# A change to a kernel

A Trainium2 kernel in raw Bass. Each change is traced through the code before it is run; then its result is given, and at the end why.

## The inputs

From the reference program:

~~~python
D_MODEL = 1024
BATCH = 1
SEQ = 256
DEPTH = 2
D_FF = 2816
FFN_RESID = 0.5
EPS = 1e-6
GM_WIDTH = 512
GM_GROUPS = 4
GM_GROUP_DIM = GM_WIDTH // GM_GROUPS
GM_CHUNK = 128
MLA_HEADS = 8
MLA_Q_RANK = 384
MLA_KV_RANK = 256
MLA_NOPE = 64
MLA_ROPE = 32
MLA_QK_DIM = MLA_NOPE + MLA_ROPE
MLA_V = 64
MLA_WIDTH = MLA_HEADS * MLA_V
ROPE_THETA = 10000.0
Q_BLOCK = 128
SSD_HEADS = 8
SSD_HEAD_DIM = 64
SSD_INNER = SSD_HEADS * SSD_HEAD_DIM
SSD_GROUPS = 2
SSD_STATE = 128
SSD_CONV = 4
SSD_CHUNK = 128
SSD_CONV_DIM = SSD_INNER + 2 * SSD_GROUPS * SSD_STATE
N_BRANCH = 3
BRANCH_WIDTH = 512
IN_WIDTHS = (2 * GM_WIDTH, MLA_Q_RANK, MLA_KV_RANK, MLA_ROPE, SSD_INNER, SSD_CONV_DIM, SSD_HEADS, N_BRANCH * D_MODEL)
IN_COLS = sum(IN_WIDTHS)
IN_OFFSETS = tuple(int(v) for v in np.cumsum(IN_WIDTHS)[:-1])
GRID_W = 64
CTX_LEN = 256
N_MIXERS = 4
MIX_RET, MIX_NAT, MIX_POOL, MIX_SWA = 0, 1, 2, 3
N_RET = len(range(MIX_RET, DEPTH, N_MIXERS))
NEG_INF = -1e30
ROPE_BASE = 10000.0
def setup_inputs(seed=0):
    out = dict(first_inputs(seed))
    for name, value in second_inputs(seed + 1).items():
        if name != "x":
            out[name + "_2"] = value
    return out
def setup_inputs(seed=0):
    import zlib
    import numpy as np
    out = dict(_drawn_inputs(seed))
    spreads = {}
    factors = {'gm_v_norm': 7.884,
     'mla_q_norm': 8.0,
     'mla_kv_norm': 6.185,
     'mla_q_gain': 8.0,
     'mla_k_gain': 8.0,
     'ssd_conv_b': 3.112,
     'b_mod_2': 6.347,
     'norm_g_2': 8.0,
     'ret_gn_g_2': 8.0,
     'nat_rpb_2': 64.0,
     'final_norm_g_2': 8.63}
    for name, (base, spread) in spreads.items():
        noise = np.random.default_rng([zlib.crc32(name.encode()), seed]).standard_normal(out[name].shape)
        drawn = base * np.exp(spread * noise) if base else spread * noise
        out[name] = jnp.asarray(drawn.astype(out[name].dtype))
    for name, factor in factors.items():
        out[name] = (out[name] * factor).astype(out[name].dtype)
    return out
~~~

## The kernel

This version passes the check below. Parts that the changes do not touch are left out, as marked.

~~~python
from contextlib import ExitStack
import concourse.bass as bass
from concourse import mybir
F32 = mybir.dt.float32
F32R = mybir.dt.float32r
I32 = mybir.dt.int32
ALU = mybir.AluOpType
ACT = mybir.ActivationFunctionType
AX = mybir.AxisListType.X
P = 128
D = 1024
KD = D // P
SEQ = 256
DEPTH = 2
# ... lines 15 to 29 left out
NRAW = 3
# ... lines 31 to 37 left out
NEXT_PART = {5: ((("nw", 0), 0), 0), 7: ((("nw", 0), 0), 1), 9: ((("nw", 1), 0), 0), 11: ((("nw", 1), 0), 1)}
KEEP_BUSY = {("mx", 0): (0, 8, 0), ("mx", 1): (0, 8, 0), ("f2", 0): (0, 10, 0), ("f2", 1): (0, 10, 0), ("f1", 1): (0, 8, 0),
             ("g1", 0): (0, 0, 10), ("r",): (0, 6, 10), ("g2", 0): (0, 0, 10), ("g1", 1): (0, 6, 10), ("n",): (0, 6, 10),
# ... lines 41 to 48 stand in the diff
    if name in (("f1", 0), ("last",)) or t != last_tile(name):
        return (("dve", 0, 512), ("act", 512, 512))
    return (("dve", 0, 256), ("dve", 256, 256), ("dve", 512, 256), ("act", 768, 256))
def scaled_part(name, t, k):
    return [c <= k * P < c + n for _, c, n in scaled_by(name, t)].index(True)
# ... lines 54 to 65 left out
C_IDENT, C_U, C_CAUSAL, C_ONES, C_NAT, C_FREQ, C_FLIP, C_END = (
    0, 128, 256, 384, 512, 576, 592, 720)
R_COS, R_SIN, R_DIST, R_END = 0, 256, 512, 1024
TWO_PI = 6.283185307179586
TP1, TP2 = 6.28125, 0.0019350051879882812
# ... lines 71 to 77 stand in the diff
            "lows_kept": "glow ulow", "probs": "pr npr", "probs_kept": "npT", "attended_hi": "yna", "scan": "cv dte expE expc st wexp", "squares": "ssa xn qkq"},
    "dve": {"parameters": "cols_copied angles lgx lg ctx_ready modc", "columns_hi": "xhv", "columns_lo": "xT yT ral rvl", "attended_lo": "yn",
# ... lines 80 to 86 stand in the diff
        for kind, stages in kinds.items() for stage in stages.split()}
class Ledger:
# ... lines 89 to 93 left out
    def sem(self, name):
        if name not in self.sems:
            self.sems[name] = self.ctx.enter_context(self.nc.semaphore(name))
        return self.sems[name]
# ... lines 98 to 111 left out
    def inc(self, stage, *key, also=(), frees=None):
        name = f"{self.name}_{KIND.get((self.name, stage), stage)}"
        n = self.l.count[name] = self.l.count.get(name, 0) + 1
        for event in ((stage, *key), *also):
            self.l.events[event] = (name, n)
        if frees is not None:
            self.l.freed[frees] = (name, n)
        return self.l.sem(name), 1
    def at(self, *event):
        return self.l.value(event)
# ... lines 122 to 124 left out
    def add(self, key, src, kt, n, by_columns=False):
# ... lines 126 to 135 left out
class Modulation:
    def __init__(self, slabs, w):
        self.halves, self.loads, self.steps, self.sums, self.rows, self.turns, self.columns = [], {}, {}, {}, {}, {}, {}
        for name, parts in MOD_PARTS.items():
            first, base = slabs.index[name, "gate", 0], len(self.halves)
            point = [mod_point(name, len(parts), i) for i in range(KD * len(parts))]
            for i, at in enumerate(point):
# ... lines 143 to 151 left out
                if k == KD - 1:
                    late = (1, 2, 3, 4) if name[0][0] == "g" else (2, 3, 5, 6)
# ... lines 154 to 157 left out
    def rows(m, k0, kt, c0, n):
        return m[k0 * P:(k0 + kt) * P, c0:c0 + n].rearrange("(k p) n -> p k n", p=P)
# ... lines 160 to 168 left out
        for half in range(2):
# ... lines 170 to 173 left out
        for half in range(2):
            s.add((("cq", l), half), rows(m, 4 * half, 4, CQ, 384), 4, 384)
        for half in range(2):
# ... lines 177 to 203 left out
        for half in range(2):
# ... lines 205 to 225 left out
    for half in range(2):
# ... lines 227 to 230 left out
def build(nc, w, consts, out, known):
    slabs = plan(w)
    mods = Modulation(slabs, w)
    with ExitStack() as ctx:
        L = Ledger(nc, ctx, known)
# ... lines 236 to 248 left out
        cst = place("cst", [P, C_FLIP])
        X = place("X", [P, 4, D])
        cols = place("cols", [P, 4, P])
        modc = place("modc", [P, DEPTH, 72, 2])
        scc = place("scc", [P, KD, 2])
        small = place("small", [P, 256])
        cs16 = place("cs16", [P, 2, 2, 16])
        aff = place("aff", [P, KD, 2])
# ... lines 257 to 263 left out
        KB = 1024
# ... lines 265 to 269 left out
        def arena(name, shape, off, dt=F32):
            t = nc.alloc_sbuf_tensor_at(name, list(shape), dt, offset=A0 + off)
            return t
        xn = arena("xn", [P, 4, D], 0)
        junk_v = arena("junk_v", [P, 512], -4 * KB)
        junk_a = arena("junk_a", [P, 512], -2 * KB)
        rowt = arena("rowt", [P, 4, P], 24 * KB)
        hh = arena("hh", [P, KF * 512], 0, F32R)
        hl = arena("hl", [P, KF * 512], 44 * KB, F32R)
        sg = arena("sg", [P, 2, 512], 88 * KB)
        us = arena("us", [P, 2, 512], 66 * KB)
        glow, ulow = arena("glow", [P, 512], 70 * KB), arena("ulow", [P, 512], 22 * KB)
        mraw = [arena(f"mraw{i}", [P, 2, D], (28 + 8 * i) * KB) for i in range(2)]
        macc = [arena(f"macc{i}", [P, 2, D], (72 + 8 * i) * KB) for i in range(2)]
# ... lines 284 to 289 stand in the diff
        xr = barena("xr", [P, 8, 259], 0)
        cv = barena("cv", [P, 8, 256], 9 * KB)
        xs = barena("xs", [P, 2, 512], 17 * KB)
# ... lines 293 to 301 left out
        cq = barena("cq", [P, 2, 384], 45 * KB)
        ckv = barena("ckv", [P, 2, 296], 48 * KB)
        wT = barena("wT", [P, 4, P], 51 * KB)
        ws = barena("ws", [P, 4, P], 53 * KB)
        merged = barena("merged", [P, 2, D], 55 * KB)
# ... lines 307 to 312 stand in the diff
        ckTh = barena("ckTh", [P, 2, 256], 23 * KB, F32R)
        ckTl = barena("ckTl", [P, 2, 256], 25 * KB, F32R)
        qk = barena("qk", [P, 2, 16, QK], 91 * KB)
# ... lines 316 to 334 left out
        Y = arena("Y", [P, 4, D], 54 * KB)
# ... lines 336 to 344 left out
        nt = arena("nt", [P, 512], 72 * KB)
# ... lines 346 to 350 left out
        ident = cst[:, C_IDENT:C_IDENT + P]
        upper = cst[:, C_U:C_U + P]
        ones = cst[:, C_ONES:C_ONES + P]
# ... lines 354 to 358 left out
        def unit(*key):
            return bank[L.known.bank_of[key]] if L.known else bank[0]
# ... lines 361 to 392 left out
        def stripe(t, n, l):
            return t[:, l, n * 512:(n + 1) * 512]
        def mirrored(a):
            return a.rearrange("p (a c) -> p a c", c=64)[:, :, ::-1]
        def view(tile, key):
            _, _, kt, n, _ = slabs.items[slabs.index[key]]
            return tile[:, 0:kt * n].rearrange("p (k n) -> p k n", n=n)
        def part_views(key, part):
            i = slabs.part_index[key, part]
            _, _, k0, kt, c0, n = slabs.parts[i]
# ... lines 403 to 415 left out
        def _(sp):
            e = Signals(L, "sp")
            def slab_range(a, b):
                for s in range(a, b):
                    key, src, _, _, _ = slabs.items[s]
                    if s >= NRAW:
                        old, _, _, _, parts = slabs.items[s - NRAW]
                        sp.wait_ge(*e.at("hi", old, parts - 1))
                        sp.wait_ge(*e.at("lo", old, parts - 1))
                    c0 = 0
                    for piece in pieces_of(src):
                        n = piece.shape[2]
                        sp.dma_start(view(raw[s % NRAW], key)[:, :, c0:c0 + n], piece).then_inc(landed[s % NRAW], 16)
                        c0 += n
                    for q in mods.loads.get(s, ()):
                        name, n, part = mods.halves[q]
                        if q >= 2:
                            sp.wait_ge(*e.at("mod_read", q - 2))
# ... lines 434 to 444 stand in the diff
            sp.dma_start(cst[:, P:C_FLIP], consts["cst"][:, P:C_FLIP]).then_inc(L.sem("cst_landed"), 16)
            slab_range(NRAW, slabs.index[("g", 0, 1, 1), 0])
            sp.dma_start(X[:, 2:4, :], w["ctx_2"][0].rearrange("(t p) n -> p t n", p=P)).then_inc(L.sem("ctx_landed"), 16)
            slab_range(slabs.index[("g", 0, 1, 1), 0], len(slabs.items))
            for t in range(2):
                for i, c in enumerate(OUT):
                    sp.wait_ge(*e.at("out_row", t, i))
                    sp.dma_start(out[0, t * P:(t + 1) * P, c], fo[:, t, c]).then_inc(L.sem("out_written"), 16)
            sp.wait_ge(L.sem("out_written"), 64)
# ... lines 454 to 456 left out
        def _(pe):
            e = Signals(L, "pe")
            def new(*key, ring="all"):
                u = RINGS[ring][L.units[ring] % len(RINGS[ring])]
                L.units[ring] += 1
                L.bank_of[key] = u
                if u in L.held:
                    pe.wait_ge(*L.reader_of(L.held[u]))
                L.held[u] = key
                return bank[u]
# ... lines 467 to 495 left out
            def feature_major_arriving(key, T, units, xh, xl, norm, ring):
                w = {0: split_ready(key, 0)}
                held = [new(*u, ring=ring) for u in units]
                for k in range(KD):
# ... lines 500 to 510 left out
                    for mc in range(2):
# ... lines 512 to 514 left out
                        if k == KD - 1:
                            also = [("used", key, mc)]
# ... lines 517 to 593 left out
            def rows_by_tile(keys, name, ps, xh, xl, k0, total, ring="all", ahead_of_tile=lambda t: None):
                tiles = sorted(ps)
                for t in tiles:
# ... lines 597 to 600 left out
                    for key in keys:
                        for part in range(slabs.items[slabs.index[key]][4]):
# ... lines 603 to 611 left out
                            if k == total:
                                m.then_inc(*e.inc(*name, t, also=used))
                            elif used:
                                m.then_inc(*e.inc("used", key, part))
            def token_major(keys, name, tiles, xh, xl, by_tile=0, ring="all", norm=None, ahead_of_tile=lambda t: None):
                ps = dict.fromkeys(tiles)
                total = sum(slabs.items[slabs.index[k]][2] for k in keys)
                k0 = 0
                for key in keys[:len(keys) - by_tile]:
# ... lines 621 to 627 stand in the diff
                else:
                    groups = (order[:-1], order[-1:]) if name in BEHIND_DOWN else (order,)
# ... lines 630 to 663 left out
            def ffn(name, T):
# ... lines 665 to 668 left out
                for g in range(GROUPS):
                    for half, part in enumerate(("gate", "up")):
                        if g == 9 and half == 1 and name in GATES_OF:
                            gate_row(GATES_OF[name])
                        first = name if g + half == 0 else None
                        if T == 256:
                            feature_pairs((name, part, g), (part, name, g), first)
                        else:
# ... lines 677 to 682 stand in the diff
                ring = "downs" if T == 256 else "all"
                for n in range(2):
# ... lines 685 to 691 left out
            def turn_parameters():
                pe.wait_ge(L.sem("cst_landed"), 16)
                pe.wait_ge(L.sem("params_landed"), L.all_params())
                pe.wait_ge(L.sem("norms_landed"), 16 * (GAIN_LOADS - 1))
                ps = new("cols", ring="params")
                for i in (1, 2, 3, 0):
# ... lines 698 to 709 stand in the diff
                    token_major([((name, l), 0), ((name, l), 1)], units, range(2), *xT[256], norm=norm, ring=ring)
                def gate_banks(br, n):
                    return {t: new("gp", l, br, n, t, ring="long" if br else "all") for t in range(2)}
# ... lines 713 to 778 left out
                        m.then_inc(*e.inc("op", l, h))
                turn_in(nm, 256)
# ... lines 781 to 786 stand in the diff
                    if i == 1:
                        turn_y(("cq", l), cq, 3, 256, ("cqn", l))
                        turn_y(("ck", l), ckv, 2, 256, ("ckn", l))
                project("z", ("zp", l))
                pe.wait_ge(*e.at("yT", ("cq", l), 2))
# ... lines 792 to 795 left out
                for k in range(2):
                    wh, wl = split_ready(("kv", l), k)
                    for n, t in ps:
                        m = mm3(ps[n, t][:, :], ckTh[:, k, t * P:(t + 1) * P], ckTl[:, k, t * P:(t + 1) * P],
                                wh[:, 0, n * 512:(n + 1) * 512], wl[:, 0, n * 512:(n + 1) * 512], k == 0, k == 1)
                        if k == 1:
                            also = [("used", ("kv", l), 1)] if n + t == 2 else []
# ... lines 803 to 1032 left out
        def first_slab(until, name):
            if name in FIRST:
                until(slabs.part_index[FIRST[name], 1])
# ... lines 1036 to 1049 left out
        def _(act):
            e = Signals(L, "act")
            split = [0]
            def until(s):
                while split[0] <= min(s, len(slabs.parts) - 1):
# ... lines 1055 to 1059 left out
                    src, hi, _ = part_views(key, part)
# ... lines 1061 to 1066 left out
            def squares(name, t, n):
                if n and squared_last(name, t):
                    return
                act.wait_ge(*e.at("X", name, t, n))
                if squared:
                    act.wait_ge(*e.at(*squared[-1]))
                squared.append(("ssa", name, t, n))
                A(junk_a[:, :], stripe(X, n, t), ACT.Square, scale=D ** -0.5,
                  accum_out=small[:, 4 * n + t:4 * n + t + 1]).then_inc(*e.inc("ssa", name, t, n))
# ... lines 1076 to 1079 left out
            def norm(name, T):
                def scaled(t):
                    act.wait_ge(*e.at("rstd", name, t))
                    if name == ("last",):
                        act.wait_ge(*e.at("by_gain", t))
                        A(fo[:, t, OUT[1]], fo[:, t, OUT[1]], ACT.Copy, scale=small[:, 8 + t:9 + t])\
                            .then_inc(*e.inc("out_row", t, 1))
                        return
                    for i, (engine, c, n) in enumerate(scaled_by(name, t)):
                        if engine == "act":
                            A(xn[:, t, c:c + n], X[:, t, c:c + n], ACT.Copy, scale=small[:, 8 + t:9 + t])\
                                .then_inc(*e.inc("xn", name, t, i))
                order, scales = tile_order(name, T), []
                if name == ("g2", 0):
# ... lines 1094 to 1098 left out
                    squares(name, 3, 1)
                    scaled(2)
# ... lines 1101 to 1110 stand in the diff
                        act.wait_ge(*e.at("used", (("f2", 1), "down", 1, 3), 1))
                    if scales and name in BEHIND_DOWN:
# ... lines 1113 to 1120 left out
            def turned(name, T, gain, bias):
                xTh = xT[T][0]
                act.wait_ge(*e.at("aff", name))
                if not bias:
                    for k in range(KD):
# ... lines 1126 to 1131 stand in the diff
                    for who in range(T // 256):
                        m = A(xn[:, 2 * who:2 * who + 2, k * P:(k + 1) * P],
                              unit("turn", name, k)[:, 256 * who:256 * who + 256].rearrange("p (t c) -> p t c", c=P),
                              ACT.Identity, scale=gain(k, who), bias=bias(k, who))
                    m.then_inc(*e.inc("xv", name, k, frees=("turn", name, k)))
            def turned_y(name, chunks, T, dst, gain=None):
                per = 512 // T
                for u in range((chunks + per - 1) // per):
                    act.wait_ge(*e.at("ty", name, u))
# ... lines 1141 to 1166 left out
            def short_hidden(name):
                def high(g):
                    act.wait_ge(*e.at("ht", name, g, 0))
                    A(hh[:, g * 512:g * 512 + 512], us[:, g % 2, :], ACT.Copy).then_inc(*e.inc("hhi", name, g, 0))
                for g in range(GROUPS):
# ... lines 1172 to 1175 left out
                    low_half(glow, "gate", name, g, "glow", "gsum")
                    behind(until, (name, "gate", g))
# ... lines 1178 to 1184 stand in the diff
                    behind(until, (name, "up", g))
                high(GROUPS - 1)
# ... lines 1187 to 1222 left out
            def parameters(g):
# ... lines 1224 to 1230 left out
                elif g == 4:
                    act.wait_ge(*e.at("lgx"))
                    A(lgs[:, 1, :], lgs[:, 1, :], ACT.Exp).then_inc(*e.inc("lge"))
                    act.wait_ge(L.sem("small_landed"), L.all_smalls())
# ... lines 1235 to 1239 left out
            def mixers(l):
                nm = ("mx", l)
                norm(nm, 256)
# ... lines 1243 to 1259 stand in the diff
                    if i == 0:
                        act.wait_ge(*e.at("xr0", l))
                    A(xr[:, 2 * i:2 * i + 2, 3:259], unit("xbc", l, i)[:, :].rearrange("p (m t) -> p m t", m=2),
                             ACT.Copy).then_inc(*e.inc("xr", l, i, frees=("xbc", l, i)))
# ... lines 1264 to 1269 left out
                for ch in range(6):
                    act.wait_ge(*e.at("conv", l, ch // 2))
                    A(cv[:, ch, :], cv[:, ch, :], ACT.Silu, bias=col(1, CVB + 8 * l + ch))
# ... lines 1273 to 1279 stand in the diff
                m.then_inc(*e.inc("cv", l))
                for n in range(2):
# ... lines 1282 to 1299 left out
                for n in (1, 0):
                    ahead(until, (("uv", l, n), 0))
                    squares_of(1 - n)
                    ahead(until, (("uv", l, n), 1))
# ... lines 1304 to 1310 stand in the diff
                act.wait_ge(*e.at("bt", l))
                A(btok[:, :, :], unit("bt", l)[:, 0:256].rearrange("p (g n) -> p g n", g=2), ACT.Copy).then_inc(*e.inc("btok", l, frees=("bt", l)))
                def sigmoids(br, n):
                    for t in range(2):
# ... lines 1315 to 1321 stand in the diff
                        attention(step + part, (("g", l, br, n), part // 2), part % 2)
                def scan_exps(c):
# ... lines 1324 to 1327 left out
                def head_turned(h):
                    act.wait_ge(*e.at("qkt", l, h))
                    A(qkT[h % 3][0:QK, :], unit("qkt", l, h)[0:QK, :], ACT.Copy).then_inc(*e.inc("qkT", l, h, frees=("qkt", l, h)))
# ... lines 1331 to 1544 left out
        def _(dve):
            e = Signals(L, "dve")
            chained = [0]
            def link(ins):
                chained[0] += 1
                ins.then_inc(L.sem("dve_chain"), 1)
                dve.wait_ge(L.sem("dve_chain"), chained[0])
# ... lines 1552 to 1559 left out
            V = nc.vector
            TT, TS, STT = V.tensor_tensor, V.tensor_scalar, V.scalar_tensor_tensor
# ... lines 1562 to 1565 left out
            def rstd(name, src, n, width):
                rstd_asked(name, src, n, width)
                dve.wait_ge(*e.at("rstd", name))
            def squares(name, t, n):
                dve.wait_ge(*e.at("X", name, t, n))
                a = stripe(X, n, t)
                link(V.tensor_tensor_reduce(junk_v[:, :], a, a, 1.0 / D, 0.0, ALU.mult, ALU.add,
                                            small[:, 4 * n + t:4 * n + t + 1]))
# ... lines 1574 to 1586 left out
            def mean_square(name, t):
                if squared_last(name, t):
                    return
                if squared_on_act(name, t):
                    dve.wait_ge(*e.at("ssa", name, t, 1))
                STT(small[:, t:t + 1], small[:, t:t + 1], EPS, small[:, 4 + t:5 + t], ALU.add, ALU.add)\
                    .then_inc(*e.inc("ms", name, t))
            def context_squares():
                nm = ("g1", 0)
# ... lines 1596 to 1603 left out
            def norm(name, T, rows=None, tiles=4):
                def scaled(t):
                    if t % 2 and (name, t) != (("g1", 0), 3) and name not in (("g2", 0), ("f1", 0)):
                        mean_square(name, t)
                    dve.wait_ge(*e.at("rstd", name, t))
                    for i, (engine, c, n) in enumerate(scaled_by(name, t)):
                        if engine == "dve":
                            TS(xn[:, t, c:c + n], X[:, t, c:c + n], small[:, 8 + t:9 + t], None, ALU.mult)\
                                .then_inc(*e.inc("xn", name, t, i))
                order, scales = tile_order(name, T), []
                if name == ("g2", 0):
# ... lines 1615 to 1624 left out
                    total(name, 3)
                    scaled(2)
# ... lines 1627 to 1641 stand in the diff
                        src, hi, _ = part_views(key, part)
                        V.tensor_copy(hi, src).then_inc(*e.inc("hi", key, part))
                    dve.wait_ge(*e.at("cols_copied", "first"))
                    return
                for t in order:
                    if name == ("g1", 0) and t == 2:
                        dve.wait_ge(*e.at("used", (("f2", 1), "down", 1, 3), 1))
# ... lines 1649 to 1665 left out
            def turned(name, T, gain, bias):
                xTh, xTl = xT[T]
                if bias:
                    def low(k):
                        dve.wait_ge(*e.at("xhv", name, k))
                        TT(tc(xTl, k), xn[:, 0:T // P, k * P:(k + 1) * P], tc(xTh, k).bitcast(F32), ALU.subtract)\
                            .then_inc(*e.inc("xT", name, k))
                    tc = lambda x, k: x[:, k, :].rearrange("p (t c) -> p t c", c=P)
                    for k in range(KD):
                        dve.wait_ge(*e.at("xv", name, k))
                        V.tensor_copy(tc(xTh, k), xn[:, 0:T // P, k * P:(k + 1) * P]).then_inc(*e.inc("xhv", name, k))
                        if k != 1:
                            low(max(k - 1, 0))
                    low(KD - 1)
                    first_slab(until, name)
                    return
                for k in range(KD):
# ... lines 1683 to 1690 stand in the diff
                    dve.wait_ge(*e.at("ty", name, u))
                    ps = unit("ty", name, u)
                    if gain is None:
# ... lines 1694 to 1696 left out
                        m.then_inc(*e.inc("yT", name, u, frees=("ty", name, u)))
# ... lines 1698 to 1752 left out
            def gate_columns(l):
# ... lines 1754 to 1758 left out
                m.then_inc(*e.inc("gcol", l))
            def summed(dst, low, part, name, g, kept, stage):
                dve.wait_ge(*e.at(kept, name, g))
                if stage == "usum" and g >= 2:
                    dve.wait_ge(*e.at("hidden", name, g - 2, 0))
                TT(dst.rearrange("p (m t) -> p m t", m=2), halves_of(part, name, g)[0],
# ... lines 1765 to 1770 stand in the diff
                    TT(hl[:, o:o + 512], us[:, g % 2, :], hh[:, o:o + 512].bitcast(F32), ALU.subtract)\
# ... lines 1772 to 1783 stand in the diff
                    mod_half(name, 2 * g + 1, 0)
                    summed(us[:, g % 2, :], ulow, "up", name, g, "ulow", "usum")
                    dve.wait_ge(*e.at("usum", name, g))
                    dve.wait_ge(*e.at("sg", name, g, 0))
                    TT(us[:, g % 2, :], us[:, g % 2, :], sg[:, g % 2, :], ALU.mult).then_inc(*e.inc("ht", name, g, 0))
# ... lines 1789 to 1791 left out
            def ffn(name, T, l=0, j=0, whos=(), nxt=None):
# ... lines 1793 to 1815 left out
                    if g == 8 and name in GATES_OF:
                        gate_columns(GATES_OF[name])
# ... lines 1818 to 1825 stand in the diff
                        TT(sg[:, t % 2, :], ps[:, :], stripe(gb, n, t // 2), ALU.mult)\
                            .then_inc(*e.inc("sgg", name, n, t, frees=("down", name, n, t)))
                        dve.wait_ge(*e.at("sgg", name, n, t))
                        TT(stripe(X, n, t), sg[:, t % 2, :], stripe(X, n, t), ALU.add)\
                            .then_inc(*e.inc("X", nxt, t, n))
# ... lines 1831 to 1842 left out
            def columns(i):
                dve.wait_ge(*e.at("cols"))
                also = [("aff", (n, l)) for n in ("f1", "mx", "f2") for l in range(DEPTH)][1:] if i == 0 else []
                first = 16 if i == 0 else 0
                V.tensor_copy(cols[:, i, first:ROWS[i]], unit("cols")[:, i * P + first:i * P + ROWS[i]])\
# ... lines 1848 to 1902 left out
            def mixers(l, rows):
                nm = ("mx", l)
# ... lines 1905 to 1910 left out
                def rank_norm(name, a, n, s):
                    for t in range(2):
                        dve.wait_ge(*e.at({"cq": "cq", "ck": "ckv"}[name], l, t))
                        link(sumsq(small[:, s + t:s + t + 1], a[:, t, 0:n], junk512[:, 0:n]))
                    rstd((name, l), small[:, s:s + 2], 2, n)
                    for t in range(2):
                        TS(a[:, t, 0:n], a[:, t, 0:n], small[:, s + 2 + t:s + 3 + t], None, ALU.mult).then_inc(*e.inc(name + "n", l, t))
                def steps_in():
                    for t in range(2):
                        m = TT(small[:, 16 + 8 * t:24 + 8 * t], ckv[:, t, 288:296], dtb[:, 0, l, :], ALU.add)
                    link(m)
                    link(TS(dte, dtv, -1.0, None, ALU.mult))
# ... lines 1923 to 1928 stand in the diff
                            src = xr[:, ch, tap:tap + 256]
                            if tap == 0:
# ... lines 1931 to 2090 left out
                def gate(br, n, step, between=lambda part: None):
                    for part in range(4):
                        attention(step + part, (("g", l, br, n), part // 2), part % 2)
                        between(part)
# ... lines 2095 to 2100 stand in the diff
                steps_in()
                ahead(until, ("xbc", l, 0))
# ... lines 2103 to 2180 left out
                def rows(t, n=1):
                    dve.wait_ge(*e.at("wop", l, n, t))
                    TT(stripe(X, n, t), unit("wop", l, n, t)[:, :], stripe(X, n, t), ALU.add)\
                        .then_inc(*e.inc("X", ("f2", l), t, n, frees=("wop", l, n, t)))
# ... lines 2185 to 2277 left out
            def rows(t, n=1):
                if n == 1 and t < 2:
                    row(3, t, n)
                    dve.wait_ge(*e.at("Y", 3, n, t))
                    TT(stripe(Y, n, t), stripe(Y, n, t), stripe(gbm, n, t // 2), ALU.mult).then_inc(*e.inc("Yg", 3, n, t))
                    dve.wait_ge(*e.at("Yg", 3, n, t))
                    gated(t, n, "X", ("g2", 0))
                    return
                dve.wait_ge(*e.at("rwp", 3, n, t))
                dve.wait_ge(*e.at("X3", "r", t, n))
                TT(stripe(Y, n, t), unit("rwp", 3, n, t)[:, :], stripe(gbm, n, t // 2), ALU.mult)\
                    .then_inc(*e.inc("Yg", 3, n, t, frees=("rwp", 3, n, t)))
                dve.wait_ge(*e.at("Yg", 3, n, t))
                gated(t, n, "X", ("g2", 0))
# ... lines 2292 to 2345 left out
                        m = V.tensor_reduce(small[:, o + s:o + s + 1], unit("nsp", i, s)[:, 256:512], AX, ALU.max)
# ... lines 2347 to 2380 left out
            def rows(t, n=1):
                dve.wait_ge(*e.at("nwp", n, t))
                dve.wait_ge(*e.at("gb", ("n",)))
                if n or t:
                    dve.wait_ge(*e.at("X", ("g2", 1), (t + 1) % 2, n if t else 0))
                TT(nt[:, :], unit("nwp", n, t)[:, :], stripe(gbn, n, 0), ALU.mult).then_inc(*e.inc("nt", n, t, frees=("nwp", n, t)))
                dve.wait_ge(*e.at("nt", n, t))
                TT(stripe(X, n, t), stripe(X, n, t), nt[:, :], ALU.add).then_inc(*e.inc("X", ("g2", 1), t, n))
# ... lines 2389 to 2418 left out
                nc.gpsimd.tensor_tensor(dst, src, minus_half.to_broadcast([P, n]), ALU.pow).then_inc(*e.inc("rstd", name))
# ... lines 2420 to 2498 left out
                nc.gpsimd.tensor_tensor(y, y, stripe(gbm, n, t // 2), ALU.mult).then_inc(*e.inc("Yg", 2, n, t))
                pool.wait_ge(*e.at("Yg", 2, n, t))
                nc.gpsimd.tensor_tensor(x, x, y, ALU.add).then_inc(*e.inc("X3", "r", t, n))
# ... lines 2502 to 2542 left out
    cst = np.zeros((P, C_END), np.float32)
# ... lines 2544 to 2549 left out
    first = np.clip(c - 8, 0, 48)
# ... lines 2551 to 2578 left out
        consts = {name: dram(f"const_{name}_dram") for name in tables}
        out = nc.dram_tensor("out_dram", (1, SEQ, D), F32, kind="ExternalOutput").ap()
        return nc, build(nc, w, consts, out, known)
    _, ledger = written(None)
    nc, _ = written(ledger)
    r = _run(nc, [arrays], core_ids=[0])
    return r.results[0]["out_dram"]
~~~

## The check

Each version is built for the chip and then run in the instruction-level simulator with its race detector on. The run must end, and the outputs must be finite and agree with the reference within bounds. A version can fail by a data race, a semaphore race, a deadlock, NaN or inf, wrong values, a read of memory that it has not written, or a refusal by the build. The simulator fills memory that was never written with NaN and refuses most reads of bytes that still belong to an earlier tile.

## Change 1, to the kernel above

~~~diff
--- before.py
+++ after.py
@@ -41,8 +41,11 @@
              ("g2", 1): (14, 6, 0), ("f1", 0): (8, 2, 0)}
 def squared_on_act(name, t):
     return t % 2 == 1 or name == ("g2", 0)
+LATE = {("f1", 0): (0, 1), ("f1", 1): (1,), ("f2", 0): (1,), ("f2", 1): (1,), ("mx", 0): (1,), ("mx", 1): (1,)}
+def late(name, t):
+    return t in LATE.get(name, ())
 def squared_last(name, t):
-    return name != ("f1", 0) and t == last_tile(name)
+    return name not in LATE and name != ("f1", 0) and t == last_tile(name)
 def last_tile(name):
     return 3 if NEXT_T[name] == 512 else 1
 def scaled_by(name, t):
@@ -71,7 +74,7 @@
 TP3 = TWO_PI - TP1 - TP2
 KINDS = {
     "pe": {"projected": "xbc dtp zp uvp cqp ckvp gp bp qp kvp wop rqp rkp rvp rgp rwp nqp nkp nvp nwp",
-           "turned": "turn ty xst bt wst qkt cols modtp", "scores": "sc rap", "probs_turned": "ptp nptp", "neighbour_scores": "nsp",
+           "factors": "frow", "turned": "turn ty xst bt wst qkt cols modtp", "scores": "sc rap", "probs_turned": "ptp nptp", "neighbour_scores": "nsp",
            "attended": "op nop rop", "scan_sums": "csb csp cbp spp", "scan_out": "yd stp yo"},
     "act": {"projection_kept": "xr z uv cq ckv xs btok q kv rqc rkc rv rg Y0 nq nk nv gate_rows",
             "columns_hi": "xv xh yh qkT pT rah", "gate_row": "grow", "parameters": "sincos lge alog scc_half scc", "mod_rows": "modrow",
@@ -80,7 +83,7 @@
             "scan_in": "dtr dtn conv daU csc dec wlog rope", "scan_weights": "diff_half cbm MT xdd ra",
             "scan_rows": "yd_in yo_in yc gvn cqn ckn ya qkr rn ry",
             "merged": "merged mtmp", "attention_max": "nmax nnm", "probs_scaled": "nps", "attended": "yb_head",
-            "residual": "X X3 sgg nt Y Yg", "mean_square": "ms half_ms", "gate_cols": "gcol", "norm_cols": "aff wT", "sums_kept": "gsum usum"},
+            "residual": "X X3 sgg nt Y Yg", "mean_square": "ms half_ms", "gate_cols": "gcol", "norm_cols": "aff wT", "factors": "fcol factor half_factor gscaled", "sums_kept": "gsum usum"},
     "pool": {"rstd": "rstd", "three_heads": "Yg X3", "padding": "xr0", "keys_rope": "kpe", "bias": "nbias"},
 }
 KIND = {(engine, stage): kind for engine, kinds in KINDS.items()
@@ -284,6 +287,7 @@
         modrow = vgain
         gcol = vgain[:, 0:48]
         grow = vgain[0:48, P:2 * P]
+        factor = arena("factor", [P, 256], -8 * KB)
         gb = nc.alloc_sbuf_tensor_at("gb", [P, 2, D], F32, offset=A0 - 16 * KB)
         def barena(name, shape, off, dt=F32):
             return nc.alloc_sbuf_tensor_at(name, list(shape), dt, offset=B0 + off)
@@ -307,6 +311,7 @@
         gates = [barena("gates01", [P, 2, D], 63 * KB)] * 2 + [barena("gates2", [P, 2, D], 9 * KB)]
         ytT = [(barena(f"yth{i}", [P, 4, 256], 71 * KB + 8 * i * KB, F32R),
                 barena(f"ytl{i}", [P, 4, 256], 75 * KB + 8 * i * KB, F32R)) for i in range(2)]
+        mx_factor = barena("mx_factor", [P, P], 33 * KB)
         tmp = barena("tmp", [P, 2, 512], 87 * KB)
         cqTh = barena("cqTh", [P, 3, 256], 17 * KB, F32R)
         cqTl = barena("cqTl", [P, 3, 256], 20 * KB, F32R)
@@ -434,11 +439,11 @@
                         if name not in (("f1", 0), ("f1", 1), ("g1", 0)) and n < 2:
                             sp.wait_ge(*e.at("turn", name, KD - 1))
                         sp.dma_start(mraw[q % 2][:, :, :], part).then_inc(mod_landed[q % 2], 16)
+            sp.dma_start(cst[:, 0:P], consts["cst"][:, 0:P]).then_inc(L.sem("ident_landed"), 16)
             for t in range(2):
                 sp.dma_start(X[:, t, :], w["x"][0, t * P:(t + 1) * P, :]).then_inc(L.sem(f"x{t}_landed"), 16)
                 for n in range(2):
                     L.events["X", ("f1", 0), t, n] = (f"x{t}_landed", 16)
-            sp.dma_start(cst[:, 0:P], consts["cst"][:, 0:P]).then_inc(L.sem("ident_landed"), 16)
             dst, src = next(row_loads())
             sp.dma_start(dst, src).then_inc(L.sem("gains_landed"), 16)
             slab_range(0, NRAW)
@@ -621,7 +626,42 @@
                     k0 = rows_by(key, name, ps, xh, xl, k0, total, norm=norm, ring=ring)
                 if by_tile:
                     rows_by_tile(keys[len(keys) - by_tile:], name, ps, xh, xl, k0, total, ring, ahead_of_tile)
+            def turn_late(name):
+                ps = {}
+                def turned(t, k):
+                    if k not in ps:
+                        ps[k] = new("turn", name, k, ring="turns")
+                    if late(name, t):
+                        pe.wait_ge(*e.at("X", name, t, k // 4))
+                    else:
+                        pe.wait_ge(*e.at("xn", name, t, scaled_part(name, t, k)))
+                    m = pe.transpose(ps[k][:, t * P:(t + 1) * P], (X if late(name, t) else xn)[:, t, k * P:(k + 1) * P], ident)
+                    if t == 1:
+                        m.then_inc(*e.inc("turn", name, k))
+                if name == ("f1", 0):
+                    for t in range(2):
+                        for k in range(KD):
+                            turned(t, k)
+                    pe.wait_ge(L.sem("gains_landed"), 16)
+                    m = pe.transpose(ps[0][:, 256:272], rowt[0:16, 0, :], ident[0:16, 0:16])
+                    m.then_inc(*e.inc("first_cols"))
+                    return
+                for k in range(4):
+                    for t in range(2):
+                        turned(t, k)
+                for t in range(2):
+                    for k in range(4, KD):
+                        turned(t, k)
+            def row_of_factors(name):
+                ps = new("frow", name, ring="mods")
+                for t in LATE[name]:
+                    pe.wait_ge(*e.at("fcol", name, t))
+                    m = pe.matmul(ps[:, t * P:(t + 1) * P], xn[:, 1, t * P:(t + 1) * P], ident, start=True, stop=True)
+                m.then_inc(*e.inc("frow", name))
             def turn_in(name, T):
+                if name in LATE:
+                    turn_late(name)
+                    return
                 order, ps = tile_order(name, T), []
                 if name == ("g1", 0):
                     groups = order[:2], order[2:3], order[3:]
@@ -677,6 +717,8 @@
                             feature_major((name, part, g), T, [(part, name, g, i) for i in range(2)], *xT[T], norm=first)
                         if name == ("f1", 0) and g + half == 0:
                             turn_parameters()
+                        if name in LATE and g + half == 0:
+                            row_of_factors(name)
                         mod_sums(name, 2 * g + half, T)
                 hv = (hh[:, 0:KF * T].rearrange("p (k t) -> p k t", t=T),
                       hl[:, 0:KF * T].rearrange("p (k t) -> p k t", t=T))
@@ -698,12 +740,6 @@
                     m = pe.transpose(ps[:, i * P:i * P + ROWS[i]], rowt[0:ROWS[i], i, :], ident[0:ROWS[i], 0:ROWS[i]])
                 m.then_inc(*e.inc("cols"))
             pe.wait_ge(L.sem("ident_landed"), 16)
-            first_columns = new("first_cols")
-            for _ in range(12):
-                pe.transpose(first_columns[:, P:2 * P], ident, ident)
-            pe.wait_ge(L.sem("gains_landed"), 16)
-            m = pe.transpose(first_columns[:, 0:16], rowt[0:16, 0, :], ident[0:16, 0:16])
-            m.then_inc(*e.inc("first_cols"))
             def mixers(l):
                 nm = ("mx", l)
                 def project(name, units, norm=None, ring="all"):
@@ -781,6 +817,7 @@
                 L.units["pairs"] = 0
                 project("cq", ("cqp", l), nm, ring="pairs")
                 project("ckv", ("ckvp", l), ring="pairs")
+                row_of_factors(nm)
                 L.units["all"] = 4
                 for i in range(4):
                     feature_major(("xbc", l, i), 256, [("xbc", l, i)], *xT[256])
@@ -1101,10 +1138,12 @@
                     first_slab(until, name)
                     scaled(3)
                     return
-                if name == ("f1", 0):
-                    squares(name, 1, 1)
-                    for t in order:
-                        scaled(t)
+                if name in LATE:
+                    if name == ("f1", 0):
+                        squares(name, 1, 1)
+                        return
+                    scaled(0)
+                    first_slab(until, name)
                     return
                 for t in order:
                     if name == ("g1", 0) and t == 2:
@@ -1126,6 +1165,8 @@
                         act.wait_ge(*e.at("turn", name, k))
                         A(xTh[:, k, :], unit("turn", name, k)[:, 0:256], ACT.Copy, scale=gain(k, 0))\
                             .then_inc(*e.inc("xh", name, k))
+                    if name != ("f1", 0):
+                        squares(name, 1, 1)
                     return
                 for k in range(KD):
                     act.wait_ge(*e.at("turn", name, k))
@@ -1178,7 +1219,7 @@
                     if name == ("f1", 0):
                         parameters(g)
                     ahead(until, (name, "up", g))
-                    act.wait_ge(*e.at("gsum", name, g))
+                    act.wait_ge(*e.at("gscaled" if name in LATE else "gsum", name, g))
                     A(sg[:, g % 2, :], sg[:, g % 2, :], ACT.Silu).then_inc(*e.inc("sg", name, g, 0))
                     mod_rows(name, 2 * g + 1)
                     low_half(ulow, "up", name, g, "ulow", "usum")
@@ -1243,17 +1284,21 @@
                 turned(nm, 256, gain1(NORMX + 8 * l), None)
                 def after(key, part):
                     until(slabs.part_index[key, part] + NSPLIT)
+                def late_factor(t):
+                    return small[:, 9:10] if t else 1.0
                 def both(name):
                     for half in range(2):
                         ahead(until, ((name, l), half))
                 both("cq")
                 for t in range(2):
                     act.wait_ge(*e.at("cqp", l, t))
-                    A(cq[:, t, :], unit("cqp", l, t)[:, 0:384], ACT.Copy).then_inc(*e.inc("cq", l, t, frees=("cqp", l, t)))
+                    if t:
+                        act.wait_ge(*e.at("rstd", nm, t))
+                    A(cq[:, t, :], unit("cqp", l, t)[:, 0:384], ACT.Copy, scale=late_factor(t)).then_inc(*e.inc("cq", l, t, frees=("cqp", l, t)))
                 both("ckv")
                 for t in range(2):
                     act.wait_ge(*e.at("ckvp", l, t))
-                    A(ckv[:, t, :], unit("ckvp", l, t)[:, 0:296], ACT.Copy).then_inc(*e.inc("ckv", l, t, frees=("ckvp", l, t)))
+                    A(ckv[:, t, :], unit("ckvp", l, t)[:, 0:296], ACT.Copy, scale=late_factor(t)).then_inc(*e.inc("ckv", l, t, frees=("ckvp", l, t)))
                 for i in range(4):
                     ahead(until, ("xbc", l, i))
                     act.wait_ge(*e.at("xbc", l, i))
@@ -1273,7 +1318,7 @@
                 ahead(until, (("z", l), 1))
                 for t in range(2):
                     act.wait_ge(*e.at("zp", l, t))
-                    A(z[:, t, :], unit("zp", l, t)[:, :], ACT.Silu).then_inc(*e.inc("z", l, t, frees=("zp", l, t)))
+                    A(z[:, t, :], unit("zp", l, t)[:, :], ACT.Silu, scale=late_factor(t)).then_inc(*e.inc("z", l, t, frees=("zp", l, t)))
                 for ch in range(6, 8):
                     act.wait_ge(*e.at("conv", l, 3))
                     m = A(cv[:, ch, :], cv[:, ch, :], ACT.Silu, bias=col(1, CVB + 8 * l + ch))
@@ -1304,7 +1349,7 @@
                     for t in range(2):
                         act.wait_ge(*e.at("uvp", l, n, t))
                         dst = gv if n else gu
-                        A(dst[:, t, :], unit("uvp", l, n, t)[:, :], ACT.Gelu).then_inc(*e.inc("uv", l, n, t, frees=("uvp", l, n, t)))
+                        A(dst[:, t, :], unit("uvp", l, n, t)[:, :], ACT.Gelu, scale=late_factor(t)).then_inc(*e.inc("uv", l, n, t, frees=("uvp", l, n, t)))
                 for t in range(2):
                     act.wait_ge(*e.at("xst", l, t))
                     A(xs[:, t, :], unit("xst", l, t)[:, :], ACT.Copy).then_inc(*e.inc("xs", l, t, frees=("xst", l, t)))
@@ -1315,7 +1360,7 @@
                         act.wait_ge(*e.at("gp", l, br, n, t))
                         if br == 1:
                             act.wait_ge(*e.at("merged", l, 0, n, t))
-                        A(stripe(gates[br], n, t), unit("gp", l, br, n, t)[:, :], ACT.Sigmoid)\
+                        A(stripe(gates[br], n, t), unit("gp", l, br, n, t)[:, :], ACT.Sigmoid, scale=late_factor(t))\
                             .then_inc(*e.inc("gate_rows", l, br, n, t, frees=("gp", l, br, n, t)))
                 def gate(br, n, step):
                     for part in range(4):
@@ -1627,15 +1672,20 @@
                     scaled(3)
                     first_slab(until, name)
                     return
+                if name in LATE and name != ("f1", 0):
+                    rows(0)
+                    squares(name, 0, 1)
+                    mean_square(name, 0)
+                    scaled(0)
+                    rows(1)
+                    return
                 if name == ("f1", 0):
                     squares(name, 0, 1)
                     for t in order:
                         mean_square(name, t)
                     dve.wait_ge(*e.at("first_cols"))
-                    V.tensor_copy(cols[:, 0, 0:16], unit("first_cols")[:, 0:16])\
-                        .then_inc(*e.inc("cols_copied", "first", also=[("aff", name)], frees=("first_cols",)))
-                    for t in order:
-                        scaled(t)
+                    V.tensor_copy(cols[:, 0, 0:16], unit("turn", name, 0)[:, 256:272])\
+                        .then_inc(*e.inc("cols_copied", "first", also=[("aff", name)]))
                     key = slabs.items[0][0]
                     dve.wait_ge(*arrival(key))
                     for part in range(2):
@@ -1683,8 +1733,23 @@
                     dve.wait_ge(*e.at("xh", name, k))
                     STT(xTl[:, k, :], unit("turn", name, k)[:, 0:256], gain(k, 0), xTh[:, k, :].bitcast(F32),
                         ALU.mult, ALU.subtract).then_inc(*e.inc("xT", name, k, frees=("turn", name, k)))
-                    if k == (1 if name[0] == "mx" else KD - 1):
+                    if k == 1 and name[0] == "mx":
                         first_slab(until, name)
+                if name != ("f1", 0):
+                    mean_square(name, 1)
+                if name[0] != "mx":
+                    first_slab(until, name)
+            def factor_columns(name):
+                for t in LATE[name]:
+                    dve.wait_ge(*e.at("rstd", name, t))
+                    if name[0] != "mx":
+                        TS(small[:, 60 + t:61 + t], small[:, 8 + t:9 + t], 0.5, None, ALU.mult).then_inc(*e.inc("half_factor", name, t))
+                    TS(xn[:, 1, t * P:(t + 1) * P], ones, small[:, 8 + t:9 + t], None, ALU.mult).then_inc(*e.inc("fcol", name, t))
+            def factor_row(name, dst):
+                t = LATE[name][0]
+                dve.wait_ge(*e.at("frow", name))
+                V.tensor_copy(dst[:, :], unit("frow", name)[:, t * P:2 * P]).then_inc(*e.inc("factor", name, frees=("frow", name)))
+                dve.wait_ge(*e.at("factor", name))
             def turned_y(name, chunks, T, dsth, dstl, gain=None):
                 per = 512 // T
                 for u in range((chunks + per - 1) // per):
@@ -1765,6 +1830,11 @@
                    low.rearrange("p (m t) -> p m t", m=2), ALU.add).then_inc(*e.inc(stage, name, g))
                 L.freed[(part, name, g, 0)] = L.events[(stage, name, g)]
             def short_hidden(name):
+                def scaled_gate(g):
+                    n = P * len(LATE[name])
+                    v = sg[:, g % 2, :].rearrange("p (m t) -> p m t", m=2)[:, :, 256 - n:256]
+                    dve.wait_ge(*e.at("gsum", name, g))
+                    TT(v, v, factor[:, 0:n].unsqueeze(1).to_broadcast([P, 2, n]), ALU.mult).then_inc(*e.inc("gscaled", name, g))
                 def low(g):
                     dve.wait_ge(*e.at("hhi", name, g, 0))
                     o = g * 512
@@ -1772,12 +1842,18 @@
                         .then_inc(*e.inc("hidden", name, g, 0))
                 for g in range(GROUPS):
                     ahead(until, (name, "gate", g))
+                    if g == 0 and name in LATE:
+                        factor_columns(name)
                     if name == ("f1", 0):
                         parameters(g)
                     mod_half(name, 2 * g, 0)
                     if g:
                         low(g - 1)
                     summed(sg[:, g % 2, :], glow, "gate", name, g, "glow", "gsum")
+                    if name in LATE:
+                        if g == 0:
+                            factor_row(name, factor[:, 0:P * len(LATE[name])])
+                        scaled_gate(g)
                     behind(until, (name, "gate", g))
                     mod_half(name, 2 * g, 1)
                     ahead(until, (name, "up", g))
@@ -1818,8 +1894,10 @@
                 def rows(t, n=1):
                     dve.wait_ge(*e.at("down", name, n, t))
                     ps = unit("down", name, n, t)
+                    if late(name, t):
+                        dve.wait_ge(*e.at("half_factor", name, t))
                     if not whos:
-                        STT(stripe(X, n, t), ps[:, :], 0.5, stripe(X, n, t), ALU.mult, ALU.add)\
+                        STT(stripe(X, n, t), ps[:, :], small[:, 60 + t:61 + t] if late(name, t) else 0.5, stripe(X, n, t), ALU.mult, ALU.add)\
                             .then_inc(*e.inc("X", nxt, t, n, frees=("down", name, n, t)))
                     else:
                         dve.wait_ge(*e.at("gb", name))
@@ -1923,6 +2001,10 @@
                     TT(dte, dte, dtv, ALU.min).then_inc(*e.inc("dtn", l))
                 def convolution(i):
                     dve.wait_ge(*e.at("xr", l, i))
+                    if i == 0:
+                        factor_row(nm, mx_factor)
+                    v = xr[:, 2 * i:2 * i + 2, 3 + P:3 + 256]
+                    link(TT(v, v, mx_factor[:, :].unsqueeze(1).to_broadcast([P, 2, P]), ALU.mult))
                     for tap in range(4):
                         for ch in (2 * i, 2 * i + 1):
                             wc = col(1, CVW + 32 * l + 8 * tap + ch)
@@ -2095,6 +2177,7 @@
                 ahead(until, (("cq", l), 0))
                 ahead(until, (("cq", l), 1))
                 ahead(until, (("ckv", l), 0))
+                factor_columns(nm)
                 rank_norm("cq", cq, 384, 208)
                 ahead(until, (("ckv", l), 1))
                 rank_norm("ck", ckv, 256, 212)
~~~

### Trace

1. The diff, hunk by hunk.
 - `LATE`/`late` are added, and `squared_last` is false for the six names.
 - Stages `frow`, `fcol`, `factor`, `half_factor`, `gscaled` enter `KINDS`.
 - `factor` [128,256] goes at A0-8 KiB, `mx_factor` [128,128] at B0+33 KiB.
 - SP loads the identity before `x`.
 - PE gains `turn_late` and `row_of_factors` (ring `mods`), called after the first gate of an ffn and after `ckv` in the mixers; the `first_cols` warm-up and bank are removed.
 - ACT `norm` is shortened, `squares(name, 1, 1)` moves behind the `xh` loop, SiLU waits on `gscaled`, and the mixer evacuations take `scale=late_factor(t)`.
 - DVE `norm` is shortened, `first_cols` is read from the turn bank, and `mean_square(name, 1)` is moved. It gains `factor_columns`, `factor_row`, `scaled_gate`, a scaled down product and a scaled `xr`.

2. Algebra of the ffn. Is every late token normalised exactly once per path? Tile 1 enters `xT` as raw X times gain. The gate is multiplied by `factor` before SiLU. The up product stays unscaled, and its missing rstd appears in `small[:, 60+t]` = 0.5*rstd in `rows`. The down product is linear per token, so hidden is silu(r*gate)*up and r*0.5 completes it. For ("f1",0), n = 256 and v is columns 0:256; for the others n = 128 and v is 128:256. The widths agree.

3. Algebra of the mixers. Consumers of `xT` are `cq`, `ckv` (296 = 256+32+8, so rope key and dt are included), `z`, `uv`, the gates and `xbc`. The first five get `scale=small[:, 9:10]` for t=1. `xbc` gets `v = xr[:, 2i:2i+2, 131:259]`, tokens 128 to 255 after the three pad columns, in `convolution(i)`, before the taps and behind a `link`. Silu, Gelu and Sigmoid apply scale first, as the Trainium skill's ScalarE page gives func(scale*in+bias). Nothing printed is missed.

4. Factor row. `fcol` writes `xn[:, 1, t*128:...]` = ones*rstd per partition. The matmul gives out[m,n] = sum over p of r[p]*ident[p,n] = r[n], the same on every partition. `factor_row` copies `[:, t*P:2*P]`: 256 columns for f1,0 and 128 otherwise, matching its destinations. Two `start=True` products in one bank use disjoint columns and nothing accumulates.

5. Who else holds `xn[:, 1, 0:256]`, arena bytes 4 to 5 KiB? `hh` group g lies at 2g KiB, so group 2 lies on it. `high(2)` waits on `ht` 2, which DVE issues after `factor_row` has waited on `frow`. The PE read is therefore finished. Groups 0 and 1 cover `xn[:, 0]`, whose transposes precede the gate product. In the other direction, `fcol` waits on rstd 1, hence on X tile 1, hence on the last down product that reads `hh`. Closed.

6. Does `scaled(0)` overwrite `hh` rows 0 to 4 KiB while down t=1 still reads? It follows `rows(0)`, whose event is the tile-0 product of n=1. Only the last keys are taken tile by tile; earlier keys were issued before. Matmuls complete in program order, per the Trainium skill's TensorE page. Exactly which keys those are is on an unprinted line; low k chunks belong to the first key.

7. First turn of f1,0. Eight banks are opened for t=0 and none is signalled until t=1. With a `turns` ring of eight this holds; its definition is left out. The gain transpose then writes bank 0, columns 256:272, after event `turn` 0 was raised. Could ACT read that bank meanwhile? ACT `turned` begins with `act.wait_ge(*e.at("aff", name))`, and `aff` is attached to the DVE copy, which waited on `first_cols`. PE, DVE and ACT therefore touch bank 0 one after another. Release comes with `xT` 0, later on DVE than the copy. Closed.

8. The other turns. k=0..3 alternate t=0, t=1, and the t=1 part needs only X n=0. Then four banks are opened for t=0 and closed for t=1 after X n=1. DVE issues `rows(1)` after `scaled(0)`, which needs only rstd 0. There is no cycle. Event `turn` 7 is still the last, so SP's wait keeps its meaning.

9. Moved statistics. `mean_square(name, 1)` waits `ssa` 1,1, raised by ACT after the eight `xh`; DVE reaches it after the eight `xT`, all of which ACT has fed. Pool then makes rstd 1. ACT's `cq` t=1 wait on rstd follows on that chain, and no link goes back to `cqp`. Pool's own loop is not printed, nor are the remaining ACT `squares` callers.

10. Deadlock around `frow` in the mixers. PE waits `fcol` before `xbc` 0; DVE makes `fcol` after `ahead(("ckv", l), 0)` and before `rank_norm`. `rank_norm("cq")`, which follows, needs ACT's `cq` and Pool's `rstd`. PE then issues `frow`, then `xbc` 0. `frow` is released by `factor_row` in `convolution(0)`, after `xr` 0. A hang would follow if the `mods` bank equalled the bank of `xbc` 0 (unit 4 of `all`); the ring tables are left out, so nothing printed shows that.

11. In the ffn, `gsum` 0 and then `factor_row` wait for `frow`, which PE issues after the first gate and, in f1,0, after `turn_parameters`. `fcol` precedes both on DVE. ACT's SiLU waits for `gscaled`. No cycle shows.

12. Space and operands. `factor` takes -8 to -7 KiB; `gb` ends at -8 and `junk_v` starts at -4. `vgain`'s place is unprinted. `mx_factor` at 33 to 33.5 KiB is clear of the printed `barena` buffers (`ckTl` ends at 27, `cq` starts at 45). Scalars are [P,1] fp32, and each `tensor_tensor` is SBUF to SBUF. `small[:, 9]` is next written by the f2 rstd, after the gates that read it. SP's swap of loads keeps both semaphores separate.

13. Weighing. No printed line fails. The riskiest new access is the bank-0 sharing of the gain columns, closed by ACT's `aff` wait, followed by the `frow` bank in the mixers, which rests on unprinted rings. The forecast is a pass, with residual risk in hidden layout and rings.

Verdict before the run: it passes the check (chance of passing: 72 in 100).

### Result

The version failed with a data race.

~~~text
RaceCondition: Single-core race (core 0)
READ(cst_60) without proper synchronization with prior op WRITE(cst_60) that updates cst_landed to 16, but this READ only waited on cst_landed >= 0. The prior op is SDMA packets on HWDGE queue of SP (qSPDynamicHW) engines 0,1,2,3,4,5,6,7,8,9,10,11,12,13,14,15 (#7 on engine 0).
Prior Instruction I-173 :  SP DMACopy out=[dt.float32@cst_60_set+128:[[592, 128], [1, 464]]] in=[dt.float32@const_cst_dram_set+128:[[720, 128], [1, 464]]] queue=qSPDynamicHW mode=Copy oob_is_err=True cce_op=AluOpType.bypass single_packet=False ant_dge_precooked=True  update:S[cst_landed]+=16
Current Instruction I-24798 : DVE TensorScalarPtr out=[dt.float32@xn_75_set+1024:[[4096, 128], [1, 128]]] in=[dt.float32@cst_60_set+384:[[592, 128], [1, 128]], dt.float32@small_65_set+8:[[256, 128], [1, 1]]] op0=AluOpType.mult reverse0=False op1=AluOpType.bypass reverse1=False apply_transpose=False is_tensor_scalar_addr=False is_scalar_tensor_tensor=False is_tensor_tensor_scan=False negate_second_output=False  update:S[dve_factors]++1
~~~

## Trying a fix

The message's prior write, I-173, is SP's load of `cst[:, P:C_FLIP]`: element offset 128, 464 columns, adding 16 to `cst_landed`. The current instruction, I-24798 on DVE, reads 128 columns at offset 384 of `cst_60`, which is `ones` (`C_ONES`), multiplies by `small` column 8 and writes `xn` at 1024, row 1 of `xn` for t=0. Only ("f1", 0) has 0 in `LATE`, so this is its `fcol` product in the added `factor_columns`. DVE has waited there for `rstd`, which follows X, and for the gains and the first slab; none orders the constants, so its count is 0. PE's wait in `turn_parameters` does not order this read. DVE needs its own wait for 16. At the head of `factor_columns` it covers every caller; the identity reads already follow PE's `ident_landed` wait.

~~~diff
--- before.py
+++ after.py
@@ -1741,4 +1741,5 @@
                     first_slab(until, name)
             def factor_columns(name):
+                dve.wait_ge(L.sem("cst_landed"), 16)
                 for t in LATE[name]:
                     dve.wait_ge(*e.at("rstd", name, t))
~~~

The wait names the full increment of the one load that fills `ones`, so every `fcol` product follows it; later calls find it met. PE already waits for the same load before it makes `frow`, so DVE gains no dependence its factor row lacked. A cycle would need SP to wait for a modulation read before that load, which is unlikely. Larger doubts are unprinted neighbours of `factor` and `mx_factor`, and the bank rings, which this first race may have hidden. Chance of passing: 77 in 100.

The patched version passed the check.

The run confirms the missing wait in `factor_columns`; the patched version was not run on a chip. The patch cures the fault and keeps the whole change. For the five later names the wait is already met, since DVE has made it in the call for ("f1", 0). For ("f1", 0) DVE gives up only running ahead of the load. That a cycle was unlikely rested partly on left-out modulation lines.

## Why change 1 failed

The rule is the Trainium skill's, from its DMA page: data has landed only at the full 16. Another engine's wait counts only if an event carries it to the reader. Before the change, the printed path was PE's wait, then `cols`, then DVE's `columns`; the new read comes ahead of it, and `frow` itself waits on `fcol`. A chip has the same missing order, so it could read unfilled `ones` and build wrong factors; whether it would in practice was not run.

The trace in hindsight. Step 4 went wrong. It wrote "`xn[:, 1, t*128:...]` = ones*rstd per partition" and followed the product onward, assuming `ones` was already in SBUF. It never asked which load fills those columns of `cst`.

Step 11 came close, noting that PE issues `frow` after `turn_parameters` and that `fcol` comes before `factor_row` on DVE. Its wording that `gsum` 0 waits for `frow` is wrong: `summed` waits for `glow`, and `factor_row` is the wait for `frow`. It used this only against deadlock, though it also shows that PE's wait on `cst_landed` cannot reach DVE's earlier read through `frow`. Step 12 checked the scalars and the separate semaphores of the swapped loads, but not which semaphore covers the tensor input. Step 13's "No printed line fails" is therefore false. The patched version, with that one wait added, passed.

To carry over. When a change adds a read of DMA-loaded data on an engine, or moves one earlier, find the semaphore of the DMA that carries exactly those columns and a wait on it that precedes the read. A wait on another engine counts only if an event passes from it to the reader first.
